# A change to a kernel

A Trainium2 kernel in Tile. Each change is traced through the code before it is run; then its result is given, and at the end why.

## The inputs

From the reference program:

~~~python
D_MODEL = 1024
BATCH = 1
SEQ = 2048
DEPTH = 1
D_MIX = D_MODEL
CONV_CH = D_MIX // 2
CONV_GROUPS = 8
CONV_WIDTH = 31
SB_HEADS = 8
SB_HEAD_DIM = 64
SB_WIDTH = SB_HEADS * SB_HEAD_DIM
Q_BLOCK = 128
D_FF = int(math.ceil((8 * D_MODEL / 3) / 256) * 256)
IN_COLS = 2 * CONV_CH + 3 * SB_WIDTH
EPS = 1e-6
kernel_name = "hymba_conformer_stickbreaking_sandwich"
_drawn_inputs = setup_inputs
def setup_inputs(seed: int = 0) -> dict:
    key = jax.random.key(seed)
    ks = jax.random.split(key, 16)
    nrm = jax.random.normal
    def gain(k, shape):
        return 1.0 + 0.05 * nrm(k, shape, jnp.float32)
    return {
        "x": nrm(ks[0], (BATCH, SEQ, D_MODEL), jnp.float32),
        "g_pre_mix": gain(ks[1], (DEPTH, D_MODEL)),
        "w_in": nrm(ks[2], (DEPTH, D_MODEL, IN_COLS), jnp.float32) * D_MODEL ** -0.5,
        "conv_w": nrm(ks[3], (DEPTH, CONV_WIDTH, 1, CONV_CH), jnp.float32) * CONV_WIDTH ** -0.5,
        "conv_b": 0.02 * nrm(ks[4], (DEPTH, CONV_CH), jnp.float32),
        "conv_ln_g": gain(ks[5], (DEPTH, CONV_CH)),
        "conv_ln_b": 0.02 * nrm(ks[6], (DEPTH, CONV_CH), jnp.float32),
        "attn_norm_g": gain(ks[7], (DEPTH, SB_HEADS, SB_HEAD_DIM)),
        "w_out": nrm(ks[8], (DEPTH, D_MIX, D_MODEL), jnp.float32) * D_MIX ** -0.5,
        "g_post_mix": gain(ks[9], (DEPTH, D_MODEL)),
        "g_pre_ffn": gain(ks[10], (DEPTH, D_MODEL)),
        "w_gate": nrm(ks[11], (DEPTH, D_MODEL, D_FF), jnp.float32) * D_MODEL ** -0.5,
        "w_up": nrm(ks[12], (DEPTH, D_MODEL, D_FF), jnp.float32) * D_MODEL ** -0.5,
        "w_down": nrm(ks[13], (DEPTH, D_FF, D_MODEL), jnp.float32) * D_FF ** -0.5,
        "g_post_ffn": gain(ks[14], (DEPTH, D_MODEL)),
    }
def setup_inputs(seed=0):
    import zlib
    import numpy as np
    out = dict(_drawn_inputs(seed))
    spreads = {}
    factors = {'conv_b': 3.474, 'conv_ln_b': 6.38}
    for name, (base, spread) in spreads.items():
        noise = np.random.default_rng([zlib.crc32(name.encode()), seed]).standard_normal(out[name].shape)
        drawn = base * np.exp(spread * noise) if base else spread * noise
        out[name] = __import__('jax').numpy.asarray(drawn.astype(out[name].dtype))
    for name, factor in factors.items():
        out[name] = (out[name] * factor).astype(out[name].dtype)
    return out
~~~

## The kernel

This version passes the check below. Parts that the changes do not touch are left out, as marked.

~~~python
from contextlib import ExitStack
from itertools import cycle
import concourse.bass as bass
import concourse.tile as tile
from concourse import mybir
from concourse.masks import make_identity
from concourse._compat import with_exitstack
F32 = mybir.dt.float32
F32R = mybir.dt.float32r
BF16 = mybir.dt.bfloat16
AF = mybir.ActivationFunctionType
ALU = mybir.AluOpType
AX = mybir.AxisListType
PSUM = bass.MemoryType.PSUM
DRAM = bass.MemoryType.DRAM
P = 128
S = 2048
D = 1024
KT = D // P
CH = 512
CB = CH // P
NH = 8
DH = 64
FF = 2816
NF = FF // P
G = 512
NG = S // G
TT = G // P
CW = 31
PAD = CW - 1
EPS = 1e-6
NEG = -1e30
NOM = 4
NA = 6
PLAN = (
    ("prep", 0, 6, ("scaled", 0, 0, 0)),
    ("gv", 0, 44),
    ("qkv", 0, 66, ("stats", 1, 1, 1), ("turned", 1, 8, 1)),
    ("prep", 1, 6),
    ("qkv", 1, 66),
    ("gv", 1, 44, ("stats", 2, 0, 1)),
    ("mix", 0, 0),
    ("out", 0, 48, ("turned", 2, 3, 1)),
    ("prep", 2, 6),
    ("qkv", 2, 66, ("residual", 0, 1, 3)),
    ("gv", 2, 44, ("stats", 3, 0, 1)),
    ("mix", 1, 0),
    ("out", 1, 48, ("turned", 3, 3, 1)),
    ("prep", 3, 6),
    ("qkv", 3, 66, ("residual", 1, 1, 3)),
    ("gv", 3, 44),
    ("mix", 2, 0),
    ("out", 2, 48, ("hscaled", 0, 4, 0)),
    ("fprep", 0, 6),
    ("c11", 0, 120, ("residual", 2, 1, 1), ("hscaled", 1, 5, 0), ("tprep", 0, 6, 2), ("hscaled", 2, 19, 0)),
    ("fprep", 2, 6),
    ("c11", 2, 120),
)
ATTN = ((80, 0.0), (832, 1.0))
TAPS = ((50, 0.0), (205, 0.168), (230, 0.25), (385, 0.418), (394, 0.5), (545, 0.668), (558, 0.75), (832, 1.0))
SUMS = ((130, 0.0), (820, 1.0))
def at(line, pos):
    for (x0, y0), (x1, y1) in zip(line, line[1:]):
        if pos < x1:
            return y0 + (y1 - y0) * max(pos - x0, 0) / (x1 - x0)
    return line[-1][1]
LAG = 4
FOLD = 3
BACK = 5
class Side:
    def __init__(self, gen, scale=1.0):
        self.gen = gen
        self.scale = scale
        self.pos = 0.0
        self.wait = None
        self.over = False
    def step(self):
        if self.over or (self.wait is not None and not self.wait()):
            return False
        self.wait = None
        try:
            r = next(self.gen)
        except StopIteration:
            self.over = True
            return False
        if callable(r):
            self.wait = r
        else:
            self.pos += r * self.scale
        return True
    def reach(self, pos):
        while self.pos < pos and self.step():
            pass
def beside(main, total, sides):
    starts = [sd.pos for sd, _ in sides]
    now = 0.0
    for r in main:
        if callable(r):
            while not r():
                if not any([sd.step() for sd, _ in sides]):
                    raise RuntimeError("nothing can go on")
            continue
        now += r / total
        for (sd, end), p0 in zip(sides, starts):
            sd.reach(p0 + (end - p0) * min(now, 1.0))
        yield r
@with_exitstack
def layer_kernel(ctx: ExitStack, tc: tile.TileContext, x, xT, g_pre_mix, w_in, conv_w, conv_b, ln_g, ln_b,
                 attn_g, w_out, g_post_mix, g_pre_ffn, w_gate, w_up, w_down, g_post_ffn, out):
    nc = tc.nc
    cp = ctx.enter_context(tc.tile_pool(name="consts", bufs=1))
    dp = ctx.enter_context(tc.tile_pool(name="scratch", bufs=1, space=DRAM))
    wp = ctx.enter_context(tc.tile_pool(name="weights", bufs=2))
    rp = ctx.enter_context(tc.tile_pool(name="rows", bufs=3))
    sp = ctx.enter_context(tc.tile_pool(name="small", bufs=2))
    mm = ctx.enter_context(tc.tile_pool(name="mm", bufs=2, space=PSUM))
    idr = cp.tile([P, P], F32R, name="idr")
    id32 = idr.bitcast(F32)
    nhalf = cp.tile([P, 8], F32, name="nhalf")
    nc.gpsimd.memset(nhalf, -0.5)
    rstd1 = cp.tile([P, S // P], F32, name="rstd1")
    rstd2 = cp.tile([P, S // P], F32, name="rstd2")
    hd = [dp.tile([P, D], F32, name=f"hd{t}") for t in range(S // P)]
    waiting = []
    def const(pool, name, src, shape):
        t = pool.tile(shape, F32, name=name)
        waiting.append((t, src))
        return t
    def load_consts(n):
        for t, src in waiting[:n]:
            nc.sync.dma_start(t, src)
        del waiting[:n]
    gpm = const(cp, "gpm", g_pre_mix, [P, KT])
    def bank(name):
        return mm.tile([P, G], F32, tag="mm", name=name)
    def ev(name, dt=F32, n=G):
        return rp.tile([P, n], dt, tag="ev", name=name, bufs=4)
    def row(name):
        return rp.tile([P, D], F32, tag="row", name=name, bufs=4)
    def gain(src):
        t = rp.tile([P, D], F32, tag="gain", name="gain", bufs=1)
        nc.sync.dma_start(t, src.partition_broadcast(P))
        return t
    def rstd_of(dst, ss, n, tag="ms"):
        w = dst.shape[-1]
        m = sp.tile([P, 8], F32, tag=tag, name=tag, bufs=4)
        nc.gpsimd.tensor_scalar(m[:, 0:w], ss, 1.0 / n, EPS, ALU.mult, ALU.add)
        nc.gpsimd.tensor_tensor(dst, m[:, 0:w], nhalf[:, 0:w], ALU.pow)
    def rms_of(dst, src):
        ss = sp.tile([P, 1], F32, tag="ss", name="ss", bufs=4)
        nc.scalar.activation(ev("junk", BF16, D), src, AF.Square, accum_out=ss)
        rstd_of(dst, ss, D)
    kept = {}
    def load_w(w, dst=None):
        src, n = w
        H = wp.tile([P, D], F32R, tag="wH", name="wH", bufs=3) if dst is None else dst[0]
        L = wp.tile([P, D], F32R, tag="wL", name="wL", bufs=3) if dst is None else dst[1]
        key = id(src), n
        if key in kept:
# ... lines 160 to 162 left out
        raw = wp.tile([P, D], F32, tag="raw", name="raw")
# ... lines 164 to 166 left out
        kept[key] = [dp.tile([P, D], F32, name=f"w{i}_{len(kept)}") for i in "HL"]
# ... lines 168 to 170 left out
    class Weights:
        def __init__(self, srcs, ahead=2):
            self.srcs = list(srcs)
            self.tiles = []
            self.n = 0
            self.ahead = ahead
        def next(self):
            while len(self.tiles) < min(self.n + 1 + self.ahead, len(self.srcs)):
                self.tiles.append(load_w(self.srcs[len(self.tiles)]))
            self.n += 1
            return self.tiles[self.n - 1]
    def split(ps, H, L):
        nc.scalar.activation(H, ps, AF.Copy)
        nc.vector.tensor_tensor(L, ps, H.bitcast(F32), ALU.subtract)
    def dense(pss, WH, WL, aH, aL):
        for k in range(KT):
            kc = slice(k * P, (k + 1) * P)
            for t, ps in enumerate(pss):
                nc.tensor.matmul(ps, WL[:, kc], aH[t](k), start=k == 0, stop=False)
            for t, ps in enumerate(pss):
                nc.tensor.matmul(ps, WH[:, kc], aH[t](k), start=False, stop=False)
            for t, ps in enumerate(pss):
                nc.tensor.matmul(ps, WH[:, kc], aL[t](k), start=False, stop=k == KT - 1)
    def to_col(rows, k, Hs, Ls, g, banks=bank):
        ps = banks("tps")
        for t in range(TT):
            nc.tensor.transpose(ps[:, t * P:(t + 1) * P], rows[t][:, k * P:(k + 1) * P], id32)
        H = Hs[k // 4][:, k % 4, :]
        nc.scalar.activation(H, ps, AF.Copy, scale=g[:, k:k + 1])
        nc.vector.scalar_tensor_tensor(Ls[k // 4][:, k % 4, :], ps, g[:, k:k + 1], H.bitcast(F32), ALU.mult,
                                       ALU.subtract)
    A = ExitStack()
    M = ExitStack()
    cm = M.enter_context(tc.tile_pool(name="mixed", bufs=1, side="right"))
    cc = ctx.enter_context(tc.tile_pool(name="mixconsts", bufs=1))
    xp = ctx.enter_context(tc.tile_pool(name="acts", bufs=1))
    C = ExitStack()
    fup = C.enter_context(tc.tile_pool(name="sums", bufs=1))
    vp = C.enter_context(tc.tile_pool(name="conv", bufs=1))
    ap = A.enter_context(tc.tile_pool(name="attn", bufs=2))
    pp = A.enter_context(tc.tile_pool(name="psum", bufs=2, space=PSUM))
# ... lines 212 to 220 left out
    msk = cc.tile([P, P], F32, name="msk")
# ... lines 222 to 224 left out
    one = cc.tile([P, 1], F32, name="one")
    nc.gpsimd.memset(one, 1.0)
    gl = []
    for c in range(CB):
        t = vp.tile([P, PAD + G], F32, name=f"glu{c}")
# ... lines 230 to 234 left out
    for g in range(NG):
        for h in range(NH):
            qd[h, g] = dp.tile([2, DH, G], F32R, name=f"qd{h}_{g}")
            kd[h, g] = dp.tile([P, G], F32R, name=f"kd{h}_{g}")
        for p in range(CB):
            vd[p, g] = dp.tile([P, 2, G], F32R, name=f"vd{p}_{g}")
    done = set()
    def need(*what):
        return lambda: all(w in done for w in what)
    xs = {}
    rows = {}
    def scaled(T):
        r = row("xrow")
        nc.sync.dma_start(r, x[T * P:(T + 1) * P, :])
        rs = sp.tile([P, 1], F32, tag="rs", name="rs", bufs=4)
        rms_of(rs, r)
        nc.vector.tensor_scalar(r, r, rs, None, ALU.mult)
        rows[T] = r
    rbs = {}
    def stats(T):
        r = row("xrow")
        nc.sync.dma_start(r, x[T * P:(T + 1) * P, :])
        rms_of(rstd1[:, T:T + 1], r)
        done.add(("stats", T))
    def turned(T):
        g, kp = divmod(T, TT)
        if kp == 0:
# ... lines 262 to 266 left out
            rb = fup.tile([P, G], F32, tag="rb", name="rb")
# ... lines 268 to 273 left out
        rows["x", T] = r
    def hscaled(T):
        assert ("h", T) in done
        r = row("hrow")
        nc.sync.dma_start(r, hd[T])
        nc.vector.tensor_scalar(r, r, rstd2[:, T:T + 1], None, ALU.mult)
        rows["h", T] = r
    def cols(rs, tiles, g, banks=bank):
        for k in range(KT):
            to_col(rs, k, *tiles, g, banks)
            yield 1
    def prep(g):
        xs[g] = xtiles()
        if g == 0:
            idle = cycle(("z", "at"))
            yield from cols([rows[t] for t in range(TT)], xs[g], gpm,
                            lambda name: pp.tile([P, G], F32, tag=next(idle), name=name))
            return
        Hs, Ls = xs[g]
        for k in range(KT):
            r = rows["x", g * TT + k // 2][:, k % 2, :]
            H = Hs[k // 4][:, k % 4, :]
# ... lines 296 to 299 left out
    def xtiles():
        Hs, Ls = [], []
        for hf in range(2):
            H = xp.tile([P, 4, G], F32R, tag="xH", name="xH", bufs=2)
            L = xp.tile([P, 4, G], F32R, tag="xL", name="xL", bufs=2)
            Hs.append(H)
            Ls.append(L)
        return Hs, Ls
    base = {"val": 0, "gate": CB, "q": 2 * CB, "k": 3 * CB, "v": 4 * CB}
    def inproj(g, order):
        Hs, Ls = xs[g]
        aH = [lambda k: Hs[k // 4][:, k % 4, :]]
        aL = [lambda k: Ls[k // 4][:, k % 4, :]]
        wts = Weights([(w_in, base[kind] + c) for kind, c in order])
        sg = None
        later = None
        for kind, c in order:
            ps = bank("inps")
            dense([ps], *wts.next(), aH, aL)
            if later is not None:
                later()
                later = None
            if kind == "gate":
                sg = ev("sg")
                nc.scalar.activation(sg, ps, AF.Sigmoid)
            elif kind == "val":
                if g > 0:
                    yield need(("taps", g - 1, c))
                    nc.gpsimd.tensor_copy(gl[c][:, 0:PAD], gl[c][:, G:G + PAD])
                nc.vector.tensor_tensor(gl[c][:, PAD:PAD + G], ps, sg, ALU.mult)
            elif kind == "v":
                vs = ev("vs")
                nc.scalar.activation(vs, ps, AF.Copy)
                def later(c=c, vs=vs):
                    pt = bank("vps").rearrange("p (t h d) -> p t h d", t=TT, h=2)
                    for t in range(TT):
                        nc.tensor.transpose(pt[:, t, :, :].rearrange("p h d -> p (h d)"), vs[:, t * P:(t + 1) * P],
                                            id32)
                    for h in range(2):
                        vt = ev("vt", F32R)
                        v4 = vt.rearrange("p (t l d) -> p t l d", t=TT, l=2)
                        split(pt[:, :, h, :], v4[:, :, 0, :], v4[:, :, 1, :])
                        nc.sync.dma_start(vd[c, g][:, h, :].bitcast(F32), vt.bitcast(F32))
                    done.add(("v", g, c))
            else:
                H = ev("qkH", F32R)
                L = ev("qkL", F32R)
                split(ps, H, L)
                for h in range(2):
                    hp = slice(h * DH, (h + 1) * DH)
                    if kind == "q":
                        dsts = (qd[2 * c + h, g][0], qd[2 * c + h, g][1])
                    else:
                        dsts = (kd[2 * c + h, g][0:DH, :], kd[2 * c + h, g][DH:P, :])
                    nc.sync.dma_start(dsts[0].bitcast(F32), H[hp, :].bitcast(F32))
                    nc.sync.dma_start(dsts[1].bitcast(F32), L[hp, :].bitcast(F32))
            if kind != "v":
                done.add((kind, g, c))
            yield 1
        if later is not None:
            later()
    conv = {}
    def taps(g):
        if g > 0:
            yield need(("mix", g - 1))
        acc = vp.tile([P, CB, G], F32, tag="acc", name="acc", bufs=1)
        conv[g] = acc
        for c in range(CB):
            yield need(("val", g, c))
            a = pp.tile([P, G], F32, tag="cv", name="cv", bufs=1)
            tc.keep_in_program_order(
                nc.vector.tensor_scalar(a, gl[c][:, 0:G], cw[:, c, 0:1], cb_[:, c:c + 1], ALU.mult, ALU.add))
            yield 1
            for k in range(1, CW):
                to = acc[:, c, :] if k == CW - 1 else a
                tc.keep_in_program_order(
                    nc.vector.scalar_tensor_tensor(to, gl[c][:, k:k + G], cw[:, c, k:k + 1], a, ALU.mult, ALU.add))
                yield 1
            done.add(("taps", g, c))
        for _ in range(LAG):
            yield 3
        yield from convnorm(g)
    def convnorm(g):
        acc = conv[g]
        for t in range(TT):
            ts_ = slice(t * P, (t + 1) * P)
            ps = bank("lps")
            for c in range(CB):
                nc.tensor.transpose(ps[:, c * P:(c + 1) * P], acc[:, c, ts_], id32)
            y = vp.tile([P, CH], F32, tag="cy", name="cy", bufs=1)
            nc.scalar.activation(y, ps, AF.Copy)
            st = sp.tile([P, 6], F32, tag="st", name="st")
            nc.vector.bn_stats(st, y)
            mv = sp.tile([P, 3], F32, tag="mv", name="mv")
            nc.vector.bn_aggr(mv[:, 0:2], st)
            rstd_of(mv[:, 2:3], mv[:, 1:2], 1, "msc")
            nc.vector.scalar_tensor_tensor(y, y, mv[:, 0:1], lng, ALU.subtract, ALU.mult)
            nc.vector.scalar_tensor_tensor(y, y, mv[:, 2:3], lnb, ALU.mult, ALU.add)
            s = vp.tile([P, CH], F32, tag="cs", name="cs", bufs=1)
            nc.scalar.activation(s, y, AF.Sigmoid)
            nc.gpsimd.tensor_tensor(s, y, s, ALU.mult)
            for _ in range(LAG):
                yield 3
            pt = bank("cps").rearrange("p (c t) -> p c t", c=CB)
            for c in range(CB):
                nc.tensor.transpose(pt[:, c, :], s[:, c * P:(c + 1) * P], id32)
            nc.scalar.activation(acc[:, :, ts_], pt, AF.Copy)
        done.add(("conv", g))
    mc = {}
    def mix(g, tiles=None):
        yield need(("conv", g), ("attn", g))
        Hs, Ls = xtiles() if tiles is None else tiles()
        mc[g] = (Hs, Ls)
        for k in range(KT):
            m = conv[g][:, k, :] if k < CB else ma[g, k - CB]
            H = Hs[k // CB][:, k % CB, :]
            nc.scalar.activation(H, m, AF.Copy)
            nc.vector.tensor_tensor(Ls[k // CB][:, k % CB, :], m, H.bitcast(F32), ALU.subtract)
        done.add(("mix", g))
        yield 1
    ma = {}
    def attn(g):
        heads = {}
        def begin(h):
            QH = ap.tile([P, G], F32R, tag="QH", name="QH")
            QL = ap.tile([P, G], F32R, tag="QL", name="QL")
            for i in range(2):
                hp = slice(i * DH, (i + 1) * DH)
                nc.sync.dma_start(QH[hp, :].bitcast(F32), qd[h, g][0].bitcast(F32))
                nc.sync.dma_start(QL[hp, :].bitcast(F32), qd[h, g][1].bitcast(F32))
            return dict(QH=QH, QL=QL, prev=[one] * TT, o=None)
        def fetch(h, c):
            K = ap.tile([P, G], F32R, tag="K", name="K")
            V = ap.tile([P, G], F32R, tag="V", name="V")
            nc.sync.dma_start(K.bitcast(F32), kd[h, c].bitcast(F32))
            nc.sync.dma_start(V.bitcast(F32), vd[h // 2, c][:, h % 2, :].bitcast(F32))
            return dict(h=h, c=c, K=K, V=V, A=[])
        def scores(u, j):
# ... lines 438 to 440 left out
            K = u["K"]
            z = pp.tile([P, G], F32, tag="z", name="z")
# ... lines 443 to 447 left out
            om = ap.tile([P, G + 1], F32, tag="om", name="om", bufs=NOM)
            nc.gpsimd.tensor_copy(om[:, G:G + 1], hd_["prev"][j])
            nc.scalar.activation(om[:, G - w:G], z[:, 0:w], AF.Sigmoid, scale=-0.125)
            a = ap.tile([P, G], F32, tag="A", name="A", bufs=NA)
# ... lines 452 to 455 left out
            pv = sp.tile([P, 1], F32, tag="pv", name="pv", bufs=8)
# ... lines 457 to 460 left out
        def values(u, b):
            hd_ = heads[u["h"]]
            diag = u["c"] == g
            if hd_["o"] is None:
                hd_["o"] = pp.tile([P, G], F32, tag="o", name="o", bufs=1)
            o = hd_["o"]
            q0 = b * P if diag else 0
            pt = pp.tile([P, G], F32, tag="at", name="at")
            for j in range(q0 // P, TT):
                nc.tensor.transpose(pt[:, j * P:(j + 1) * P], u["A"][j][:, b * P:(b + 1) * P], id32)
            TH = ap.tile([P, G], F32R, tag="TH", name="TH")
            TL = ap.tile([P, G], F32R, tag="TL", name="TL")
# ... lines 473 to 478 left out
        def fold_halves(h):
            p = h // 2
            if h % 2 == 0:
                ot = ap.tile([P, TT, 2, DH], F32, tag="ot", name="ot", bufs=1)
# ... lines 483 to 485 left out
            pf = pp.tile([P, TT, 2, DH], F32, tag="at", name="pf")
# ... lines 487 to 489 left out
            if h % 2 == 1:
                o3 = ot.rearrange("p t h d -> p (t h) d")
                sq = ap.tile([P, 2 * TT, DH], F32, tag="oT", name="sq", bufs=1)
                nc.scalar.activation(sq, o3, AF.Square)
                ss = sp.tile([P, 2, 8], F32, tag="ss8", name="ss8")
# ... lines 495 to 497 left out
        def back(h):
            p = h // 2
            ot = pair[p]
            pt = pp.tile([P, G], F32, tag="at", name="po")
            for j in range(TT):
                nc.tensor.transpose(pt[:, j * P:(j + 1) * P], ot[:, j, :, :].rearrange("p h d -> p (h d)"), id32)
            m = cm.tile([P, G], F32, tag=f"ma{p}", name="ma", bufs=2)
            nc.scalar.activation(m, pt, AF.Copy, scale=ag[:, p:p + 1])
            ma[g, p] = m
# ... lines 507 to 509 left out
        for n in range(len(units) + 1):
# ... lines 511 to 530 left out
            if last is not None and last["c"] == 0:
                h = last["h"]
                oT = ap.tile([P, G], F32, tag="oT", name="oT", bufs=1)
# ... lines 534 to 539 left out
        for _, fn, a in later:
# ... lines 541 to 545 left out
    def outproj(g, rows_, n=2):
        Hs, Ls = mc[g]
        wts = Weights([(w_out, n) for n in range(KT)])
        for e in range(2):
            es = slice(e * G, (e + 1) * G)
            for kp in range(0, CB, n):
                ws = [wts.next() for _ in range(n)]
                for t in range(TT):
                    us = slice(t * P, (t + 1) * P)
                    ps = bank("ops")
                    for i in range(2 * n):
                        k = 2 * kp + i
                        H, L = (h[k // CB][:, k % CB, us] for h in (Hs, Ls))
                        WH, WL = (m[:, i % 2 * G:(i % 2 + 1) * G] for m in ws[i // 2])
                        nc.tensor.matmul(ps, L, WH, start=i == 0, stop=False)
                        nc.tensor.matmul(ps, H, WH, start=False, stop=False)
                        nc.tensor.matmul(ps, H, WL, start=False, stop=i == 2 * n - 1)
                    if kp == 0:
                        nc.scalar.activation(rows_[t][:, es], ps, AF.Copy)
                    else:
                        nc.vector.tensor_tensor(rows_[t][:, es], ps, rows_[t][:, es], ALU.add)
                    if t % 2 or n == 1 and t == TT - 1:
                        yield 1 / (1 + (n == 1))
        ys[g] = rows_
        done.add(("out", g))
    def big():
        t = [cm.tile([P, 2, D], F32, tag="big", name="big", bufs=2) for _ in range(2)]
        return [t[i // 2][:, i % 2, :] for i in range(TT)]
    gpo = []
    def residual(T, keep=False):
        g, t = divmod(T, TT)
        if t == 0:
            gpo.append(gain(g_post_mix))
        y = ys[g][t]
        r = [ev("xr2") for _ in range(2)]
        for e in range(2):
            nc.sync.dma_start(r[e], x[T * P:(T + 1) * P, e * G:(e + 1) * G])
        rs = sp.tile([P, 1], F32, tag="rs", name="rs", bufs=4)
        rms_of(rs, y)
        nc.vector.scalar_tensor_tensor(y, y, rs, gpo[-1], ALU.mult, ALU.mult)
        for e in range(2):
            es = slice(e * G, (e + 1) * G)
            nc.gpsimd.tensor_tensor(y[:, es], y[:, es], r[e], ALU.add)
        nc.sync.dma_start(hd[T], y)
        rms_of(rstd2[:, T:T + 1], y)
        done.add(("h", T))
# ... lines 592 to 594 left out
    HF = NF // 2
    add, sub, mult = ALU.add, ALU.subtract, ALU.mult
    W = (w_gate, w_up)
    def two(t):
        return t[:, 0:G], t[:, G:2 * G]
    def four(t):
        return [t[:, i, :] for i in range(4)]
    def f32(t):
        return t.bitcast(F32)
    def matmul(ps, a, b, **flags):
        return nc.tensor.matmul(ps, a, b, skip_group_check=True, **flags)
    stored = {}
    def store(t, *key):
        stored[key] = dp.tile([P, t.shape[-1]], F32, name="_".join(str(k) for k in key))
        nc.sync.dma_start(stored[key], t)
    fx = {}
    def ffn_in(g):
        Hs, Ls = fx[g] = xtiles()
        for k in range(KT):
            to_col([rows["h", g * TT + t] for t in range(TT)], k, Hs, Ls, gpf)
            for i, ts in enumerate((Hs, Ls)):
                store(f32(ts[k // 4][:, k % 4, :]), "fx", g, k, i)
            yield 1
    def c11(g):
        Hs, Ls = fx[g]
        wts = Weights([(w, j) for j in range(HF) for w in W], 1)
        for j in range(HF):
            ws = [wts.next(), wts.next()]
            pss = [bank("c11") for _ in W]
            for hf in range(2):
                for i, ps in enumerate(pss):
                    WH, WL = ws[i]
                    for k in range(4):
                        kc = slice((4 * hf + k) * P, (4 * hf + k + 1) * P)
                        matmul(ps, WL[:, kc], Hs[hf][:, k, :], start=hf == 0 and k == 0, stop=False)
                        matmul(ps, WH[:, kc], Hs[hf][:, k, :], start=False, stop=False)
                        matmul(ps, WH[:, kc], Ls[hf][:, k, :], start=False, stop=k == 3)
                    c = ev("c")
                    nc.scalar.activation(c, ps, AF.Copy)
                    store(c, "c11", g, i, j, hf)
                    yield 0.5
    def sums():
        def piece(w, j, e):
            t = fup.tile([P, G], F32, tag="sum", name="sum", bufs=3)
            nc.sync.dma_start(t, w[j][:, e * G:(e + 1) * G])
            return t
        def combine(c, a, b, op, *key):
            nc.gpsimd.tensor_tensor(c, a, b, op)
            store(c, *key)
        for j in range(HF):
            for i, w in enumerate(W):
                a21, a22, a11 = piece(w, j + HF, 0), piece(w, j + HF, 1), piece(w, j, 0)
                combine(a22, a21, a22, add, "S", i, j, 5)
                yield 1
                combine(a21, a21, a11, sub, "S", i, j, 7)
                yield 1
                combine(a11, a22, a11, sub, "S", i, j, 6)
                yield 1
                a12 = piece(w, j, 1)
                combine(a12, a12, a11, sub, "S", i, j, 3)
                yield 1
        for j in range(HF):
            b12, b11, b22 = piece(w_down, j, 1), piece(w_down, j, 0), piece(w_down, j + HF, 1)
            combine(b11, b12, b11, sub, "wd", 5, j)
            yield 1
            combine(b12, b12, b22, sub, "wd", 7, j)
            yield 1
            combine(b22, b22, b11, sub, "wd", 6, j)
            yield 1
            b21 = piece(w_down, j + HF, 0)
            combine(b21, b21, b22, sub, "wd", 4, j)
            yield 1
    def input_sums(g, k, tmp):
        def turn(k, name):
            ps = bank(name)
            for t in range(TT):
                nc.tensor.transpose(ps[:, t * P:(t + 1) * P], rows["h", (g + 1) * TT + t][:, k * P:(k + 1) * P], id32)
            return ps
        def piece(k, i):
            t = ev("piece")
            nc.sync.dma_start(t, stored["fx", g, k, i])
            return t
        def halves(n, t):
            H, L = ev("bH", F32R), ev("bL", F32R)
            nc.scalar.activation(H, t, AF.Copy)
            nc.vector.tensor_tensor(L, t, f32(H), sub)
            store(f32(H), "B", g, n, k, 0)
            store(f32(L), "B", g, n, k, 1)
        lo, hi = gpf[:, k:k + 1], gpf[:, k + 4:k + 5]
        t1, b22, t3 = tmp
        p12, p22 = turn(k, "b12"), turn(k + 4, "b22")
        nc.scalar.activation(b22, p22, AF.Copy, scale=hi)
        nc.vector.scalar_tensor_tensor(t1, p12, lo, piece(k, 0), mult, sub)
        nc.vector.scalar_tensor_tensor(t3, p12, lo, b22, mult, sub)
        nc.gpsimd.tensor_tensor(t1, t1, piece(k, 1), sub)
        halves(3, b22)
        halves(5, t1)
        halves(7, t3)
        nc.gpsimd.tensor_tensor(b22, b22, t1, sub)
        halves(6, b22)
        nc.vector.tensor_tensor(t1, piece(k + 4, 0), b22, sub)
        nc.vector.tensor_tensor(t1, t1, piece(k + 4, 1), add)
        halves(4, t1)
    tmp_ = []
    def tprep(T):
        g, k = divmod(T, TT)
        if k == 0:
            t = cm.tile([P, 2, D], F32, tag="big", name="tmp", bufs=2)
            tmp_[:] = [t[:, i // 2, i % 2 * G:(i % 2 + 1) * G] for i in range(3)]
        input_sums(g, k, tmp_)
    qkv = [(kind, c) for c in range(CB) for kind in ("q", "k", "v")]
    gv = [(kind, c) for c in range(CB) for kind in ("gate", "val")]
    def chain(gens):
        for gen in gens:
            yield from gen
    attn_s = Side(chain(attn(g) for g in range(NG)), 1 / (8 * NH * P * sum(16 * g + 10 for g in range(NG))))
    taps_s = Side(chain(taps(g) for g in range(NG)), 1 / (NG * (CB * CW + LAG * 3 * (1 + TT))))
    sums_s = Side(sums(), 1 / (12 * HF))
    fns = {"prep": (prep, 8), "qkv": (lambda g: inproj(g, qkv), 12), "gv": (lambda g: inproj(g, gv), 8),
           "out": (lambda g: outproj(g, big()), 8), "mix": (mix, 1), "fprep": (ffn_in, 8), "c11": (c11, 2 * HF)}
    quick = {"scaled": scaled, "stats": stats, "turned": turned, "hscaled": hscaled, "residual": residual,
             "tprep": tprep}
    sides = ((attn_s, ATTN), (taps_s, TAPS), (sums_s, SUMS))
    pos = 0
    for name, g, cost, *mid in PLAN:
        fn, total = fns[name]
        pos += cost
        todo = []
        for what, q, first, every in mid:
            todo += [(first + every * t, t, quick[what], q * TT + t) for t in range(TT)]
        todo.sort(key=lambda e: e[0])
        def due(n):
            while todo and n >= todo[0][0]:
                _, _, f_, q = todo.pop(0)
                f_(q)
        due(0)
        load_consts(1)
        n = 0
        gen = fn(g)
        for r in beside(gen, total, [(sd, at(line, pos)) for sd, line in sides]):
            n += r
            due(n)
            if name != "prep":
                load_consts(9)
            if attn_s.over and taps_s.over:
                break
        due(1e9)
    while any([sd.step() for sd, _ in sides]):
        pass
    assert all(sd.over for sd, _ in sides)
    A.close()
    with ExitStack() as E:
        ep = E.enter_context(tc.tile_pool(name="late", bufs=1, reuse_waits="tile"))
        fb = E.enter_context(tc.tile_pool(name="fpsum", bufs=6, space=PSUM, reuse_waits="tile"))
        def gu(name):
            return fb.tile([P, G], F32, tag="gu", name=name)
        def operand(*slots, dt=F32R):
            return [pool.tile([P, 4, G], dt, tag=tag, name=f"{tag}_", bufs=2 if pool is xp else 1)
                    for pool, tag in slots]
        e = [(ep, f"e{i}") for i in range(6)]
        x2 = [(xp, "xH"), (xp, "xL")]
        def late():
            ts = operand(*e[0:4])
            return ts[0:2], ts[2:4]
        for _ in mix(NG - 1, late):
            pass
        for r in gen:
            pass
        for r in outproj(NG - 1, big()):
            pass
        free = [t[:, 0:G] for t in gl] + [vp.tile([P, CH], F32, tag=n, name=n, bufs=1) for n in ("cy", "cs")]
        free += four(vp.tile([P, CB, G], F32, tag="acc", name="accf", bufs=1))
        free += [fup.tile([P, G], F32, tag="rb", name="rbf")]
        free += [fup.tile([P, G], F32, tag="sum", name="sumf", bufs=3) for _ in range(3)]
        free += [lng, lnb]
        s1_, c_, u_ = cycle(free[0:2]), cycle(free[2:4]), cycle(free[4:8])
        gs, us, tmp = cycle(free[8:12]), cycle(free[12:15]), free[13:16]
        def product(ps, n, A, B, start):
            (AH, AL), (BH, BL) = A[n], B[n]
            for k in range(4):
                kc = slice(k * P, (k + 1) * P)
                for a, b, first, last in ((AL, BH, k == 0, False), (AH, BH, False, False), (AH, BL, False, k == 3)):
                    tc.keep_in_program_order(
                        matmul(ps, a[:, kc], b[:, k, :], start=start and first, stop=last))
        def operands(g, slots):
            B = {}
            for n, sl in slots:
                B[n] = operand(*sl)
                for i, t in enumerate(B[n]):
                    for k in range(4):
                        nc.sync.dma_start(f32(t[:, k, :]), stored["B", g, n, k, i])
            return B
        def weights(i, j, A):
            ra = row("a22")
            nc.sync.dma_start(ra[:, 0:G], W[i][j + HF][:, G:2 * G])
            raws = []
            for ns in ((6, 5), (7, 3)):
                r = wp.tile([P, D], F32, tag="raw", name="raw")
                for t, n in zip(two(r), ns):
                    nc.sync.dma_start(t, stored["S", i, j, n])
                raws.append((r, ns))
            h = rp.tile([P, D], F32R, tag="row", name="a22h", bufs=4)
            H, L = two(h)
            nc.scalar.activation(H, ra[:, 0:G], AF.Copy)
            nc.vector.tensor_tensor(L, ra[:, 0:G], f32(H), sub)
            A[4] = H, L
            for r, ns in raws:
                yield
                H = wp.tile([P, D], F32R, tag="wH", name="wH", bufs=3)
                L = wp.tile([P, D], F32R, tag="wL", name="wL", bufs=3)
                nc.scalar.activation(H, r, AF.Copy)
                nc.gpsimd.tensor_tensor(L, r, f32(H), sub)
                A[ns[0]], A[ns[1]] = zip(two(H), two(L))
        u = {}
        def gated(at, c):
            s = next(gs)
            nc.scalar.activation(s, c, AF.Sigmoid)
            nc.vector.tensor_tensor(s, c, s, mult)
            u[at] = s
        def times_up(at, c):
            nc.vector.tensor_tensor(u[at], c, u[at], mult)
        def hidden(g, j):
            a11, a12, a21, a22 = u[1, 1], u[2, 1], u[1, 2], u[2, 2]
            s1, s2, s4 = (next(us) for _ in range(3))
            nc.vector.tensor_tensor(s1, a21, a22, add)
            nc.vector.tensor_tensor(s2, s1, a11, sub)
            nc.vector.tensor_tensor(a21, a21, a11, sub)
            nc.vector.tensor_tensor(s4, a12, s2, sub)
            for n, t in ((1, a11), (2, a12), (4, a22), (5, s1), (6, s2), (7, a21), (3, s4)):
                store(t, "u", g, n, j)
        blocks = [(i, j) for j in range(HF) for i in range(2)]
        def fetch_first(g, i, j):
            ts = next(s1_), next(c_)
            for hf, t in enumerate(ts):
                nc.sync.dma_start(t, stored["c11", g, i, j, hf])
            return ts
        def five(g, B, todo):
            A, A1 = {}, {}
            for _ in weights(*blocks[0], A):
                pass
            first = fetch_first(g, *blocks[0])
            for n, (i, j) in enumerate(blocks):
                A1 = {}
                ahead = weights(*blocks[n + 1], A1) if n + 1 < len(blocks) else iter(())
                out = times_up if i else gated
                s1, c = first
                b2, b3 = gu("b2"), gu("b3")
                next(ahead, None)
                if n + 1 < len(blocks):
                    first = fetch_first(g, *blocks[n + 1])
                product(b2, 6, A, B, True)
                u2 = next(u_)
                nc.vector.tensor_tensor(u2, b2, s1, add)
                product(b3, 5, A, B, True)
                out((1, 1), c)
                next(ahead, None)
                product(b2, 7, A, B, False)
                u3 = next(u_)
                nc.vector.tensor_tensor(u3, b2, s1, add)
                nc.vector.tensor_tensor(u3, b3, u3, add)
                out((2, 2), u3)
                product(b3, 3, A, B, False)
                next(ahead, None)
                nc.vector.tensor_tensor(b3, b3, u2, add)
                out((1, 2), b3)
                product(b2, 4, A, B, False)
                nc.vector.tensor_tensor(b2, b2, s1, add)
                out((2, 1), b2)
                if i:
                    hidden(g, j)
                A = A1
                for fn, *args in todo.get(n, ()):
                    fn(*args)
        B = operands(0, [(6, x2), (5, x2), (7, e[4:6]), (3, e[0:2]), (4, e[2:4])])
        todo = {}
        for t in range(TT):
            todo[t] = [(residual, (NG - 1) * TT + t, True)]
            todo[t + TT + 1] = [(input_sums, NG - 2, t, tmp)]
        R = []
        B2 = {}
        def second():
            M.close()
            R.append(ctx.enter_context(tc.tile_pool(name="ffnt", bufs=1, side="right", reuse_waits="tile")))
            r = [(R[0], f"t{i}") for i in range(4)]
            B2.update(operands(NG - 2, [(6, r[0:2]), (5, r[2:4])]))
        todo[2 * TT + 1] = [(second,)]
        five(0, B, todo)
        B2.update(operands(NG - 2, [(7, e[4:6]), (3, e[0:2]), (4, e[2:4])]))
        five(NG - 2, B2, {})
        r = [(R[0], f"t{i}") for i in range(4)]
        hl, x5 = operand(*x2), operand(*x2)
        raw_ = operand(*r[0:2], dt=F32)
        wr, ur = (cycle(four(t)) for t in raw_)
        wHr, wLr, uHr, uLr = (cycle(four(t)) for t in (*hl, *x5))
        c11s, s1s, u2s, u3s = (four(t) for t in operand(*r[2:4], *e[4:6], dt=F32))
        hrows = [t[:, i:i + 2, :].rearrange("p a t -> p (a t)") for t in operand(*e[0:4], dt=F32) for i in (0, 2)]
        gm = gain(g_post_ffn)
        junk = free[0]
        def fetch(g, n, j):
            w, t = next(wr), next(ur)
            plain = {1: (j, 0), 2: (j + HF, 0), 3: (j + HF, 1)}
            if n in plain:
                f, c = plain[n]
                nc.sync.dma_start(w, w_down[f][:, c * G:(c + 1) * G])
            else:
                nc.sync.dma_start(w, stored["wd", n, j])
            nc.sync.dma_start(t, stored["u", g, n, j])
            WH, WL, UH, UL = (next(r) for r in (wHr, wLr, uHr, uLr))
            nc.scalar.activation(WH, w, AF.Copy)
# ... lines 904 to 908 left out
        def squares(T, c, t, eng=nc.gpsimd):
            g, q = T // (2 * TT), T % (2 * TT)
            if g not in ss:
                ss[g] = sp.tile([P, 2, 8], F32, tag="ss8", name="ss")
            nc.scalar.activation(junk, t, AF.Square, scale=D ** -0.5, accum_out=ss[g][:, c, q:q + 1])
            eng.tensor_tensor(t, t, gm[:, c * G:(c + 1) * G], mult)
        def finish(T, r, cs):
            ms = sp.tile([P, 1], F32, tag="msf", name="msf", bufs=4)
            g, q = T // (2 * TT), T % (2 * TT)
            nc.gpsimd.tensor_scalar(ms, ss[g][:, 0, q:q + 1], ss[g][:, 1, q:q + 1], EPS, add, add)
            rs = sp.tile([P, 1], F32, tag="rs", name="rs", bufs=4)
            nc.gpsimd.tensor_tensor(rs, ms, nhalf[:, 0:1], ALU.pow)
            for (c, t) in enumerate(cs):
                cs_ = slice(c * G, (c + 1) * G)
                nc.vector.scalar_tensor_tensor(r[:, cs_], t, rs, r[:, cs_], mult, add)
            nc.sync.dma_start(out[T * P:(T + 1) * P, :], r)
        LASTJ = 3
        slots = [(g, n, j) for g in (0, NG - 2) for n in (1, 2, 6, 7, 4, 5, 3) for j in range(HF)]
        got = []
        jobs = []
        new = cycle((lambda: [gu("dps") for _ in range(TT)],
                     lambda: [gu("dps"), gu("dps"), bank("dps"), bank("dps")]))
        pss = None
        def slot(i, t, ps):
            g, n, j = slots[i]
            WH, WL, UH, UL = got[i]
            tc_ = slice(t * P, (t + 1) * P)
            for a, b, first, last in ((UL, WH, n in (1, 6, 5) and j == 0, False), (UH, WH, False, False),
                                      (UH, WL, False, j == HF - 1)):
                tc.keep_in_program_order(matmul(ps, a[:, tc_], b, start=first, stop=last))
        for i, (g, n, j) in enumerate(slots):
            TA, TB = g * TT, (g + 1) * TT
# ... lines 941 to 986 left out
    def cols(w):
        w = w.reshape(KT, P, -1, P)
        return np.ascontiguousarray(w.transpose(2, 1, 0, 3)).reshape(-1, P, D)
    def halves(w):
        w = w.reshape(CB, 2, P, 2, G)
        return np.ascontiguousarray(w.transpose(3, 0, 2, 1, 4)).reshape(-1, P, D)
    def part(v):
        return np.ascontiguousarray(v.reshape(-1, P).T)
# ... lines 995 to 1012 left out
def kernel(**inputs):
# ... lines 1014 to 1020 left out
    for name, a in _layout(inputs):
        a = _np.ascontiguousarray(a)
        arrays[f"in_{name}_dram"] = a
        args.append(nc.dram_tensor(f"in_{name}_dram", a.shape, _mybir.dt.from_np(a.dtype), kind="ExternalInput").ap())
    args.append(nc.dram_tensor("out_0_dram", (S, D), _mybir.dt.float32, kind="ExternalOutput").ap())
# ... lines 1026 to 1030 left out
~~~

## The check

Each version is built for the chip and then run in the instruction-level simulator with its race detector on. The run must end, and the outputs must be finite and agree with the reference within bounds. A version can fail by a data race, a semaphore race, a deadlock, NaN or inf, wrong values, a read of memory that it has not written, or a refusal by the build. The simulator fills memory that was never written with NaN and refuses most reads of bytes that still belong to an earlier tile. Tile gives a tile its slot at its first write; tiles of one tag take their slots in the order in which the code first writes them, while other ready work may be reordered; a deadlock over slots is found when the kernel is built.

## Change 1, to the kernel above

~~~diff
--- before.py
+++ after.py
@@ -48,23 +48,27 @@
     ("out", 1, 48, ("turned", 3, 3, 1)),
     ("prep", 3, 6),
     ("qkv", 3, 66, ("residual", 1, 1, 3)),
-    ("gv", 3, 44),
+    ("gv", 3, 44, ("hscaled", 0, 4, 0)),
+    ("fprep", 0, 6),
+    ("c11", 0, 120, ("hscaled", 1, 1, 0), ("tprep", 0, 3, 5)),
     ("mix", 2, 0),
-    ("out", 2, 48, ("hscaled", 0, 4, 0)),
-    ("fprep", 0, 6),
-    ("c11", 0, 120, ("residual", 2, 1, 1), ("hscaled", 1, 5, 0), ("tprep", 0, 6, 2), ("hscaled", 2, 19, 0)),
+    ("out", 2, 48),
+    ("residual", 2, 0),
+    ("hscaled", 2, 0),
     ("fprep", 2, 6),
     ("c11", 2, 120),
 )
-ATTN = ((80, 0.0), (832, 1.0))
-TAPS = ((50, 0.0), (205, 0.168), (230, 0.25), (385, 0.418), (394, 0.5), (545, 0.668), (558, 0.75), (832, 1.0))
-SUMS = ((130, 0.0), (820, 1.0))
+ATTN = ((100, 0.0), (842, 1.0))
+TAPS = ((50, 0.0), (205, 0.168), (228, 0.25), (240, 0.25), (380, 0.418), (392, 0.5), (400, 0.5), (535, 0.668),
+        (555, 0.75), (690, 0.75), (838, 1.0))
+SUMS = ((250, 0.0), (830, 1.0))
 def at(line, pos):
     for (x0, y0), (x1, y1) in zip(line, line[1:]):
         if pos < x1:
             return y0 + (y1 - y0) * max(pos - x0, 0) / (x1 - x0)
     return line[-1][1]
 LAG = 4
+TAPLAG = 8
 FOLD = 3
 BACK = 5
 class Side:
@@ -376,7 +380,7 @@
                     nc.vector.scalar_tensor_tensor(to, gl[c][:, k:k + G], cw[:, c, k:k + 1], a, ALU.mult, ALU.add))
                 yield 1
             done.add(("taps", g, c))
-        for _ in range(LAG):
+        for _ in range(TAPLAG):
             yield 3
         yield from convnorm(g)
     def convnorm(g):
@@ -604,9 +608,9 @@
     def matmul(ps, a, b, **flags):
         return nc.tensor.matmul(ps, a, b, skip_group_check=True, **flags)
     stored = {}
-    def store(t, *key):
+    def store(t, *key, eng=nc.sync):
         stored[key] = dp.tile([P, t.shape[-1]], F32, name="_".join(str(k) for k in key))
-        nc.sync.dma_start(stored[key], t)
+        eng.dma_start(stored[key], t)
     fx = {}
     def ffn_in(g):
         Hs, Ls = fx[g] = xtiles()
@@ -631,39 +635,49 @@
                         matmul(ps, WH[:, kc], Ls[hf][:, k, :], start=False, stop=k == 3)
                     c = ev("c")
                     nc.scalar.activation(c, ps, AF.Copy)
-                    store(c, "c11", g, i, j, hf)
+                    store(c, "c11", g, i, j, hf, eng=nc.scalar)
                     yield 0.5
     def sums():
         def piece(w, j, e):
             t = fup.tile([P, G], F32, tag="sum", name="sum", bufs=3)
             nc.sync.dma_start(t, w[j][:, e * G:(e + 1) * G])
             return t
+        late = []
         def combine(c, a, b, op, *key):
             nc.gpsimd.tensor_tensor(c, a, b, op)
-            store(c, *key)
+            late.append((c, *key))
+        def flush(n):
+            while len(late) > n:
+                store(*late.pop(0))
         for j in range(HF):
             for i, w in enumerate(W):
                 a21, a22, a11 = piece(w, j + HF, 0), piece(w, j + HF, 1), piece(w, j, 0)
+                yield 1
                 combine(a22, a21, a22, add, "S", i, j, 5)
                 yield 1
                 combine(a21, a21, a11, sub, "S", i, j, 7)
-                yield 1
                 combine(a11, a22, a11, sub, "S", i, j, 6)
                 yield 1
+                flush(0)
                 a12 = piece(w, j, 1)
+                yield 1
                 combine(a12, a12, a11, sub, "S", i, j, 3)
                 yield 1
+                flush(0)
         for j in range(HF):
             b12, b11, b22 = piece(w_down, j, 1), piece(w_down, j, 0), piece(w_down, j + HF, 1)
+            yield 1
             combine(b11, b12, b11, sub, "wd", 5, j)
             yield 1
             combine(b12, b12, b22, sub, "wd", 7, j)
-            yield 1
             combine(b22, b22, b11, sub, "wd", 6, j)
             yield 1
+            flush(0)
             b21 = piece(w_down, j + HF, 0)
+            yield 1
             combine(b21, b21, b22, sub, "wd", 4, j)
             yield 1
+            flush(0)
     def input_sums(g, k, tmp):
         def turn(k, name):
             ps = bank(name)
@@ -708,10 +722,17 @@
         for gen in gens:
             yield from gen
     attn_s = Side(chain(attn(g) for g in range(NG)), 1 / (8 * NH * P * sum(16 * g + 10 for g in range(NG))))
-    taps_s = Side(chain(taps(g) for g in range(NG)), 1 / (NG * (CB * CW + LAG * 3 * (1 + TT))))
-    sums_s = Side(sums(), 1 / (12 * HF))
+    taps_s = Side(chain(taps(g) for g in range(NG)), 1 / (NG * (CB * CW + 3 * (TAPLAG + LAG * TT))))
+    sums_s = Side(sums(), 1 / (15 * HF))
     fns = {"prep": (prep, 8), "qkv": (lambda g: inproj(g, qkv), 12), "gv": (lambda g: inproj(g, gv), 8),
            "out": (lambda g: outproj(g, big()), 8), "mix": (mix, 1), "fprep": (ffn_in, 8), "c11": (c11, 2 * HF)}
+    def each(fn):
+        def gen(g):
+            for t in range(TT):
+                fn(g * TT + t)
+                yield 1
+        return gen
+    fns["residual"], fns["hscaled"] = (each(residual), TT), (each(hscaled), TT)
     quick = {"scaled": scaled, "stats": stats, "turned": turned, "hscaled": hscaled, "residual": residual,
              "tprep": tprep}
     sides = ((attn_s, ATTN), (taps_s, TAPS), (sums_s, SUMS))
@@ -767,8 +788,8 @@
         free += [fup.tile([P, G], F32, tag="rb", name="rbf")]
         free += [fup.tile([P, G], F32, tag="sum", name="sumf", bufs=3) for _ in range(3)]
         free += [lng, lnb]
-        s1_, c_, u_ = cycle(free[0:2]), cycle(free[2:4]), cycle(free[4:8])
-        gs, us, tmp = cycle(free[8:12]), cycle(free[12:15]), free[13:16]
+        s1_, c_, u_ = cycle(free[0:2]), cycle(free[2:3]), cycle(free[3:6])
+        gs, us = cycle(free[6:12]), cycle(free[12:15])
         def product(ps, n, A, B, start):
             (AH, AL), (BH, BL) = A[n], B[n]
             for k in range(4):
@@ -820,56 +841,77 @@
             nc.vector.tensor_tensor(s2, s1, a11, sub)
             nc.vector.tensor_tensor(a21, a21, a11, sub)
             nc.vector.tensor_tensor(s4, a12, s2, sub)
-            for n, t in ((1, a11), (2, a12), (4, a22), (5, s1), (6, s2), (7, a21), (3, s4)):
-                store(t, "u", g, n, j)
+            late.extend((t, "u", g, n, j)
+                        for n, t in ((1, a11), (4, a22), (7, a21), (2, a12), (5, s1), (6, s2), (3, s4)))
+        late = []
+        def flush(n):
+            for _ in range(min(n, len(late))):
+                store(*late.pop(0))
         blocks = [(i, j) for j in range(HF) for i in range(2)]
-        def fetch_first(g, i, j):
-            ts = next(s1_), next(c_)
-            for hf, t in enumerate(ts):
-                nc.sync.dma_start(t, stored["c11", g, i, j, hf])
-            return ts
         def five(g, B, todo):
-            A, A1 = {}, {}
-            for _ in weights(*blocks[0], A):
+            NB = len(blocks)
+            class Block:
+                def __init__(self, n):
+                    self.n = n
+                    self.i, self.j = blocks[n]
+                    self.A = {}
+                    self.ahead = weights(*blocks[n], self.A)
+                    next(self.ahead)
+                    self.s1 = next(s1_)
+                    nc.sync.dma_start(self.s1, stored["c11", g, self.i, self.j, 0])
+                def mul(self, ps, n, start):
+                    product(ps, n, self.A, B, start)
+                    flush(2)
+                def first(self):
+                    self.b2 = gu("b2")
+                    self.mul(self.b2, 6, True)
+                    self.u2 = next(u_)
+                    nc.vector.tensor_tensor(self.u2, self.b2, self.s1, add)
+            b = Block(0)
+            for _ in b.ahead:
                 pass
-            first = fetch_first(g, *blocks[0])
-            for n, (i, j) in enumerate(blocks):
-                A1 = {}
-                ahead = weights(*blocks[n + 1], A1) if n + 1 < len(blocks) else iter(())
-                out = times_up if i else gated
-                s1, c = first
-                b2, b3 = gu("b2"), gu("b3")
-                next(ahead, None)
-                if n + 1 < len(blocks):
-                    first = fetch_first(g, *blocks[n + 1])
-                product(b2, 6, A, B, True)
-                u2 = next(u_)
-                nc.vector.tensor_tensor(u2, b2, s1, add)
-                product(b3, 5, A, B, True)
+            b.first()
+            for n in range(NB):
+                out = times_up if b.i else gated
+                c = next(c_)
+                nc.sync.dma_start(c, stored["c11", g, b.i, b.j, 1])
+                b3 = gu("b3")
+                b.mul(b3, 5, True)
+                nxt = Block(n + 1) if n + 1 < NB else None
                 out((1, 1), c)
-                next(ahead, None)
-                product(b2, 7, A, B, False)
+                b.mul(b.b2, 7, False)
                 u3 = next(u_)
-                nc.vector.tensor_tensor(u3, b2, s1, add)
+                nc.vector.tensor_tensor(u3, b.b2, b.s1, add)
                 nc.vector.tensor_tensor(u3, b3, u3, add)
                 out((2, 2), u3)
-                product(b3, 3, A, B, False)
-                next(ahead, None)
-                nc.vector.tensor_tensor(b3, b3, u2, add)
+                if nxt:
+                    next(nxt.ahead)
+                    nxt.first()
+                b.mul(b3, 3, False)
+                if nxt:
+                    next(nxt.ahead, None)
+                nc.vector.tensor_tensor(b3, b3, b.u2, add)
                 out((1, 2), b3)
-                product(b2, 4, A, B, False)
-                nc.vector.tensor_tensor(b2, b2, s1, add)
-                out((2, 1), b2)
-                if i:
-                    hidden(g, j)
-                A = A1
+                b.mul(b.b2, 4, False)
+                nc.vector.tensor_tensor(b.b2, b.b2, b.s1, add)
+                out((2, 1), b.b2)
+                if b.i:
+                    hidden(g, b.j)
+                b = nxt
                 for fn, *args in todo.get(n, ()):
                     fn(*args)
+            flush(9)
         B = operands(0, [(6, x2), (5, x2), (7, e[4:6]), (3, e[0:2]), (4, e[2:4])])
         todo = {}
+        tmp = []
+        def tprep2(k):
+            if k == 0:
+                t = rp.tile([P, D], F32, tag="gain", name="tmp", bufs=1)
+                tmp.extend([*two(t), free[15]])
+            input_sums(NG - 2, k, tmp)
         for t in range(TT):
             todo[t] = [(residual, (NG - 1) * TT + t, True)]
-            todo[t + TT + 1] = [(input_sums, NG - 2, t, tmp)]
+            todo[2 * t + TT + 1] = [(tprep2, t)]
         R = []
         B2 = {}
         def second():
@@ -877,7 +919,7 @@
             R.append(ctx.enter_context(tc.tile_pool(name="ffnt", bufs=1, side="right", reuse_waits="tile")))
             r = [(R[0], f"t{i}") for i in range(4)]
             B2.update(operands(NG - 2, [(6, r[0:2]), (5, r[2:4])]))
-        todo[2 * TT + 1] = [(second,)]
+        todo[3 * TT] = [(second,)]
         five(0, B, todo)
         B2.update(operands(NG - 2, [(7, e[4:6]), (3, e[0:2]), (4, e[2:4])]))
         five(NG - 2, B2, {})
~~~

### Trace

1. Hunks in order.
- PLAN: `fprep 0` and `c11 0` move before `mix 2`. `hscaled 0` goes into `gv 3`. `tprep` in `c11 0` goes from (6, 2) to (3, 5). `residual 2` and `hscaled 2` become own entries. Touches tags row, big, ev, mm, xH/xL, gain.
- ATTN, TAPS, SUMS and TAPLAG: pacing of the side generators.
- `store(..., eng=)`: c11 stores issue from the scalar queue.
- `sums`: stores deferred through `late`/`flush`; 5 yields per group; tag sum, 3 slots.
- Scales of `taps_s` and `sums_s`; `each`.
- `free` regrouped: s1_ 0:2, c_ 2:3, u_ 3:6, gs 6:12, us 12:15; tmp becomes a gain tile plus `free[15]`.
- `hidden`: stores deferred. `five`: `Block` starts the next block's product 6 early. `tprep2` at 5, 7, 9, 11; `second` at 12.

2. Plan order. Do the asserts and reads hold? Residual 0 runs in `qkv 2`, so `hscaled 0` in `gv 3` passes `assert ("h", T) in done`. Residual 1 runs in `qkv 3`, before `hscaled 1`. Residual 2 follows `out 2`. The xH/xL pairs run xs[3], fx[0], mc[2], fx[2], each finished before the next. Tag big: tmp takes one slot after ys[1] is finished by residual 1, and is finished before `out 2`. In tag row, four h0 rows are read by `fprep 0`, then four h1 rows by tprep, then four h2 rows. These close.

3. Pacing. Sum of costs: `gv 3` ends at 560, `fprep 0` 566, `c11 0` 686, `out 2` 734, `fprep 2` 740, `c11 2` 860. ATTN reaches 1.0 at 842, inside `c11 2`; `gen` after the loop is still the last c11, since `c11 2` is the last entry of PLAN. Taps yields CB·CW + 3·TAPLAG + 3·LAG·TT per group, which is the new scale. Taps(3) waits on `need(("mix", g - 1))`; `beside` steps the sides while main waits. The ma tags have 2 buffers, for g=2 and g=3. Closed.

4. `sums`. Does deferral let a value be overwritten before its store? a22 is final at S5, a21 at S7, a11 at S6; `flush(0)` emits the three stores before `a12 = piece(w, j, 1)` takes a slot. The w_down loop has the same shape: 5, 7, 6, flush, then b21. 15 yields per j match `15 * HF`. Closed.

5. `tprep` at (3, 5) in `c11 0`. `todo` holds 3, 8, 13, 18. c11 yields 0.5 four times per j, in the order (hf0,i0), (hf0,i1), (hf1,i0), (hf1,i1). Trip j=0 ends at n=2.0. In j=1: 2.5 after (hf0,i0), 3.0 after (hf0,i1). So `due(3.0)` fires in the middle of j=1. The old 6, 8, 10, 12 were all even, hence ends of a j.

6. What is live at n=3.0? `pss = [bank("c11") for _ in W]` takes two tiles of tag mm, and the pool has `bufs=2`. Both still have their hf=1 matmuls (start False) and their second `nc.scalar.activation(c, ps, AF.Copy)` to come, so neither can be released before these. `input_sums(0, 0, tmp)` is now written into the program: `p12, p22 = turn(k, "b12"), turn(k + 4, "b22")`, two more banks of mm. Their transposes must await release of pss[0] and pss[1] of j=1.

7. Is that alone a deadlock? Not by itself: Tile may run the hf=1 matmuls ahead of the transposes, since neither depends on the other and c11's matmuls are not kept in program order. Convnorm's `bank("lps")` can land mid-j too, and it uses no tile of tag ev. The question is whether pss can be released without anything of `input_sums`.

8. Follow pss[0]'s release. It needs the hf=1 activation, which writes `c = ev("c")`, tag ev with 4 slots. In code order that c comes after all ev tiles of `input_sums`: the pieces, then `H, L = ev("bH", F32R), ev("bL", F32R)` of `halves(3, b22)`, and so on. Tiles of one tag are first written in code order, so c(j=1, hf=1, i=0) cannot take its slot before bH has. bH is written by `nc.scalar.activation(H, t, AF.Copy)` from b22, which is written by `nc.scalar.activation(b22, p22, AF.Copy, scale=hi)`, which reads bank b22, which needs a slot held by pss.

The cycle: bank b12/b22 → release of pss → activation into c → ev slot after bH → b22 → bank b22.

Slot counts do not help either. The pieces stay live until `scalar_tensor_tensor(t1, p12, ...)` has read them, and that needs bank b12; ten bH/bL tiles plus pieces must precede c through 4 slots. The cycle is independent of the left-out lines: `input_sums`, `c11`, `bank` and `ev` are all printed. A side that inserted another mm tile at 2.5 would only lengthen the wait.

9. Check against the passing code. With even marks, both pss tiles have their last access already written when `input_sums` comes, and their c tiles precede bH in ev. The old `residual` at 1 to 4 fell mid-j too, but calls `ev` and `rms_of`, with no `bank`, in the printed lines. The new `hscaled 1` at 1 uses only row. So mark 3 is the new element; mark 13 (j=6: 12 to 14, again after (hf0,i1)) repeats it, while 8 and 18 are even.

10. Remaining places: `five`. u_ with three slots: u2(0)=0, u3(0)=1, u2(1)=2, u3(1)=0 after u2(0) was read, u2(2)=1, u3(2)=2; fine. gs with six slots: j=0 uses 0 to 3; j=1 uses 4, 5, then 0 and 1, which held a11 and a22; these are first in `late`, flushed after product 5. The seven stores are out after four products. The three us tiles are rewritten only at the next `hidden`. Weights: next #1 sets A[4], #2 sets 6 and 5 before `nxt.first()`, #3 sets 7 and 3. The third wH slot is free after product 3 of the block before. gu has 6 slots and 3 live. Closed.

11. tmp of `tprep2`: the gain slot is free after residual 15 at n=3; `free[15]` is in no cycle; `second` at 12 follows k=3 at 11. The `late` function is consumed by `mix(NG - 1, late)` before the name is rebound. `flush(9)` empties the at most seven left. `store` from the ACT queue is an ordinary DMA; the Trainium skill's DMA page gives ACT as an HWDGE issuer, and Tile's waits order it after the activation. Closed.

12. Weighing: one fault, met at scheduling of `c11 0` at j=1. It does not depend on timing, since the mm and ev orders both come from the code. The forecast is a slot deadlock found by the build.

Verdict before the run: it deadlocks (chance of passing: 5 in 100).

### Result

The version deadlocked.

~~~text
DeadlockException: Deadlock detected!
Tile gain_17330 (needed by I-17331, InstDMACopy from kernel.py::146) is waiting for a slot of tag 'gain' (without tag= or offset=, a tile's tag is its name) of pool 'rows' (bufs=1); all of that tag's slots are held by gain_15575.
Tile b12_14002 (needed by I-14003, InstMatmult from kernel.py::685) is waiting for a slot of tag 'mm' of pool 'mm' (bufs=2); all of that tag's slots are held by c11_13966, c11_13967.
Tile raw_14369 (needed by I-14370, InstDMACopy from kernel.py::168) is waiting for a slot of tag 'raw' (without tag= or offset=, a tile's tag is its name) of pool 'weights' (bufs=2); all of that tag's slots are held by raw_14207, raw_14217.
Tile wH_14205 (needed by I-14209, InstActivation from kernel.py::169) is waiting for a slot of tag 'wH' (without tag= or offset=, a tile's tag is its name) of pool 'weights' (bufs=3); all of that tag's slots are held by wH_13956, wH_14108, wH_14118.
If the tiles on a line above must be live at the same time, raise bufs= for their tag or give some of them another tag.
  line 1068, in kernel: with _tile.TileContext(nc, schedule_with_timeline_sim=True) as tc:
~~~

## Trying a fix

Steps 5 to 9 found this: `b12_14002` waits for tag mm, held by `c11_13966` and `c11_13967`, the pair of trip j=1 cut by `due(3.0)`. Every `tprep` mark must be even; moving only the first would leave mark 13 splitting j=6. The other waiting lines are taken as consequences.

~~~diff
--- before.py
+++ after.py
@@ -51,5 +51,5 @@
     ("gv", 3, 44, ("hscaled", 0, 4, 0)),
     ("fprep", 0, 6),
-    ("c11", 0, 120, ("hscaled", 1, 1, 0), ("tprep", 0, 3, 5)),
+    ("c11", 0, 120, ("hscaled", 1, 1, 0), ("tprep", 0, 4, 4)),
     ("mix", 2, 0),
     ("out", 2, 48),
~~~

The marks become 4, 8, 12 and 16, each after the fourth yield of a trip. Both c11 banks and all their `ev("c")` tiles are then written before `input_sums`, so the cycle does not close. The rows loaded at mark 1 are ready in program order, and the big tile ends before `out 2`. The remaining risk is a fault hidden behind this one, in the reordered plan or in the rewritten `five`; steps 10 and 11 found none. Chance of passing: 83 in 100.

The patched version passed the check.

The run confirms that the four marks 4, 8, 12 and 16 pass the check and that no second deadlock stood behind the first; the patched version was not run on a chip. It did not try each mark alone, nor show the `ev` leg of the cycle. The patch cures the fault and adds no ordering edge. It moves the marks 3, 13 and 18 to 4, 12 and 16, leaves the mark 8 where it was, and keeps the rest of the change.

## Why change 1 failed

The rule that decides is Tile's: tiles of one tag are first written in code order, so work inserted while a trip is open comes ahead of that trip's last `ev("c")` tiles. The `ev` leg is likely rather than shown, since the message names no ev tile. Before the change `("tprep", 0, 6, 2)` protected these lines: its marks 6, 8, 10 and 12 all end trips.

On a chip. The build stops while the instructions are being ordered, so no program exists and nothing reaches a chip.

The trace in hindsight. The forecast was right, by the cause the message shows. Steps 5 to 8 decided it; the ev leg rests on the code.

Step 8 is false in "The pieces stay live until `scalar_tensor_tensor(t1, p12, ...)` has read them": that reads only `piece(k, 0)`; the other three are read by later subtractions and an add. Its order "the pieces, then" bH holds for only two of the four: both `piece(k + 4, ...)` tiles come after `halves(6, b22)`. The cycle stands without either. Step 9's "The old `residual` at 1 to 4 fell mid-j too" holds only for marks 1 and 3; 2 and 4 end trips.

The patched version keeps the rest of the change, so the conclusions of steps 4, 10 and 11 are borne out in the simulator.

To carry over. When a schedule mark moves work into a generator, work out which yield it lands on, and check whether tiles still open there fill a tag the inserted work needs while their release needs a later tile of another tag the inserted work uses first.
